# A change to a kernel

A Trainium2 kernel in raw Bass. Each change is traced through the code before it is run; then its result is given, and at the end why.

## The inputs

From the reference program:

~~~python
D_MODEL = 1024
BATCH = 1
SEQ = 512
DEPTH = 1
DEC_BATCH = 8
DEC_SEQ = 4
PAST_LEN = 1024
PAGE_SIZE = 128
D_MIX = D_MODEL
D_A = D_MIX // 4
G_A = 4
GD_A = D_A // G_A
CHUNK = 128
HEAD_DIM = 64
H_B = (D_MIX - D_A) // HEAD_DIM
D_B = H_B * HEAD_DIM
D_IN = 2 * D_A + 3 * D_B
DILATED = ((128, 1), (512, 4), (2048, 16))
WIN_MAX = max(w for w, _ in DILATED)
QBLK = 128
ROT_DIM = HEAD_DIM // 4
ROPE_THETA = 500000.0
PEER_HEADS = 8
N_KEYS = 128
N_EXPERTS = N_KEYS * N_KEYS
D_KEY = 256
DK_HALF = D_KEY // 2
TOPK = 16
TOK_BLK = 256
EPS = 1e-6
NEG = -1e30
kernel_name = "hybrid_gmlp_dilated_peer_step"
_drawn_inputs = setup_inputs
def setup_inputs(seed: int = 0) -> dict:
    key = jax.random.key(seed)
    ks = jax.random.split(key, 20)
    buf = min(WIN_MAX, PAST_LEN)
    f32 = jnp.float32
    nrm = lambda k, shape, sc: jax.random.normal(k, shape, f32) * sc
    return {
        "x_prompt": nrm(ks[0], (BATCH, SEQ, D_MODEL), 1.0),
        "x_sample": nrm(ks[1], (DEC_BATCH, DEC_SEQ, D_MODEL), 1.0),
        "cache_k_win": nrm(ks[2], (DEPTH, DEC_BATCH, buf, H_B, HEAD_DIM), 1.0),
        "cache_v_win": nrm(ks[3], (DEPTH, DEC_BATCH, buf, H_B, HEAD_DIM), 1.0),
        "attn_norm": 1.0 + nrm(ks[4], (DEPTH, D_MODEL), 0.02),
        "w_in": nrm(ks[5], (DEPTH, D_MODEL, D_IN), D_MODEL ** -0.5),
        "ln_v_g": 1.0 + nrm(ks[6], (DEPTH, D_A), 0.02),
        "ln_v_b": nrm(ks[7], (DEPTH, D_A), 0.02),
        "w_s": nrm(ks[8], (DEPTH, G_A, CHUNK, CHUNK), CHUNK ** -0.5),
        "b_s": 1.0 + nrm(ks[9], (DEPTH, G_A, CHUNK), 0.1),
        "w_out": nrm(ks[10], (DEPTH, D_MIX, D_MODEL), D_MIX ** -0.5),
        "ffn_norm": 1.0 + nrm(ks[11], (DEPTH, D_MODEL), 0.02),
        "peer_w_q": nrm(ks[12], (DEPTH, D_MODEL, PEER_HEADS * D_KEY), D_MODEL ** -0.5),
        "peer_sub_keys": nrm(ks[13], (DEPTH, PEER_HEADS, 2, N_KEYS, DK_HALF), DK_HALF ** -0.5),
        "peer_u": nrm(ks[14], (DEPTH, N_EXPERTS, D_MODEL), D_MODEL ** -0.5),
        "peer_v": nrm(ks[15], (DEPTH, N_EXPERTS, D_MODEL), 0.25),
        "final_norm": 1.0 + nrm(ks[16], (D_MODEL,), 0.02),
    }
def setup_inputs(seed=0):
    import zlib
    import numpy as np
    out = dict(_drawn_inputs(seed))
    spreads = {}
    factors = {'attn_norm': 2.829,
     'ln_v_g': 19.484,
     'ln_v_b': 20.205,
     'ffn_norm': 9.695,
     'final_norm': 23.367}
    for name, (base, spread) in spreads.items():
        noise = np.random.default_rng([zlib.crc32(name.encode()), seed]).standard_normal(out[name].shape)
        drawn = base * np.exp(spread * noise) if base else spread * noise
        out[name] = __import__('jax').numpy.asarray(drawn.astype(out[name].dtype))
    for name, factor in factors.items():
        out[name] = (out[name] * factor).astype(out[name].dtype)
    return out
~~~

## The kernel

This version passes the check below. Parts that the changes do not touch are left out, as marked.

~~~python
import math
from contextlib import ExitStack
import numpy as np
import concourse.bass as bass
from concourse import mybir
from concourse.alu_op_type import AluOpType as ALU
ACT = mybir.ActivationFunctionType
AX = mybir.AxisListType
F32 = mybir.dt.float32
U32 = mybir.dt.uint32
P = 128
D = 1024
KD = D // P
SEQ = 512
NB, NS = 8, 4
NSAMP = NB * NS
PAST = 1024
DA, DB, NH, HD = 256, 768, 12, 64
GA = 4
PAIRS = NH // 2
TOK = SEQ + NSAMP
TILES = [(t * P, P) for t in range(SEQ // P)] + [(SEQ, NSAMP)]
NT = len(TILES)
SAMP = NT - 1
HALF = DB // 2
CHUNKS = [("uv", 0, 2 * DA)] + [(n, 2 * DA + i * DB + j * HALF, HALF)
                                for i, n in enumerate("qkv") for j in range(2)]
# ... lines 28 to 36 left out
CG, NCG = 32, 3
OUT_COLS = ((0, 192), (192, 384), (384, 512))
GROWS = SROWS // NCG
HEADS = 8
# ... lines 41 to 63 stand in the diff
    with ctx:
        def sb(name, n, dt=F32):
            return ctx.enter_context(nc.sbuf_tensor(name, [P, n], dt))
        def sem(name):
            return ctx.enter_context(nc.semaphore(name))
        area_w = sb("area_w", 16384)
        area_r = sb("area_r", 14720)
        area_t = sb("area_t", KD * TOK)
        area_x = sb("area_x", NT * D)
        area_v = sb("area_v", 6400)
        area_c = sb("area_c", 3328)
        def cut(area, a, *dims):
            n = math.prod(dims)
            v = area[:, a:a + n]
            if len(dims) == 2:
                v = v.rearrange("p (a b) -> p a b", a=dims[0])
            if len(dims) == 3:
                v = v.rearrange("p (a b c) -> p a b c", a=dims[0], b=dims[1])
            return v
# ... lines 83 to 93 left out
        s_first = cut(area_w, RING * PIECE + D, HEADS, 2 * NKEYS)
        cand = cut(area_w, RING * PIECE + 3 * D, TOPK * TOPK)
        cand_left = cut(area_w, RING * PIECE + 3 * D + 256, TOPK * TOPK)
# ... lines 97 to 104 stand in the diff
        featT = cut(area_t, 0, KD, TOK)
        x_tile = [x_first] + [cut(area_x, t * D, D) for t in range(1, NT)]
        SR = 4
# ... lines 108 to 110 left out
        q_col_first = [cut(area_x, 2 * HALF + c * P, P) for c in range(2)]
        REST = TOK - P
        q_col_rest = [cut(area_x, c * REST, REST) for c in range(2)]
# ... lines 114 to 119 left out
        OROWS = (NCG - 1) * CG + GROWS
# ... lines 121 to 125 left out
        y_junk = cut(area_v, NT * D, D)
# ... lines 127 to 135 left out
        w_s32 = cut(area_c, 3232, GA * NS)
        blockm = cut(area_c, 3248, NSAMP)
# ... lines 138 to 143 stand in the diff
        ident = sb("ident", P)
        iota = sb("iota", TOPK)
        small = sb("small", 24)
        eps = sb("eps", 1)
        att = sb("att", 2 * SR * 4)
        s_left = sb("s_left", 2 * NKEYS)
        tops_all = sb("tops", SLOTS)
        tops = tops_all[:].rearrange("p (h k) -> p h k", h=HEADS)
        rt = sb("rt", 8 * TOPK)
        rtu = sb("rtu", 5 * TOPK, U32)
        eid = sb("eid", 2 * SLOTS, U32)
        eidx = sb("eidx", SLOTS)
        eidT = sb("eidT", 2 * SLOTS, U32)
        gate = sb("gate", SLOTS)
        gate_grp = sb("gate_grp", NSAMP)
        hid_two = sb("hid", 2 * SLOTS)
        hid = [hid_two[:, s * SLOTS:(s + 1) * SLOTS] for s in range(2)]
        val = [rt[:, c * TOPK:(c + 1) * TOPK] for c in range(2)]
        pick = [rt[:, (4 + c) * TOPK:(5 + c) * TOPK] for c in range(2)]
        top = rt[:, 6 * TOPK:7 * TOPK]
# ... lines 164 to 172 left out
        bank = [ctx.enter_context(nc.psum_tensor(f"bank{i}", [P, 2, 512], F32)) for i in range(4)]
        def half(i):
            return bank[i // 2][:, i % 2, :]
        def wide(i, n):
            return bank[i].rearrange("p a b -> p (a b)")[:, 0:n]
        acc = bank[0]
        x_cur = wide(1, D)
# ... lines 180 to 186 left out
        k_out, v_out, y_out = sem("k_out"), sem("v_out"), sem("y_out")
        dv = sem("dv")
        eps_set, summed, ln_stats, ln_root = sem("eps_set"), sem("summed"), sem("ln_stats"), sem("ln_root")
# ... lines 190 to 197 left out
        p_turned, pT_ready, pv_done, att_ready = sem("p_turned"), sem("pT_ready"), sem("pv_done"), sem("att_ready")
        o_copied, o_turned = sem("o_copied"), sem("o_turned")
        out_done, x2_ready, squared2, xn_ready = sem("out_done"), sem("x2_ready"), sem("squared2"), sem("xn_ready")
        xn_turned, xnT_ready = sem("xn_turned"), sem("xnT_ready")
        qz, wz = sem("qz"), sem("wz")
        q_done, q_copied = [sem(f"q_done{c}") for c in range(2)], [sem(f"q_copied{c}") for c in range(2)]
        s_done, s_ready = sem("s_done"), sem("s_ready")
# ... lines 205 to 210 stand in the diff
        samp_gates = sem("samp_gates")
        eid_ready, eidx_ready, eid_samp_ready = sem("eid_ready"), sem("eidx_ready"), sem("eid_samp_ready")
        eid_turned, eidT_ready = sem("eid_turned"), sem("eidT_ready")
        route_link = sem("route_link")
        acc_read, y_squared, y_ready = sem("acc_read"), sem("y_squared"), sem("y_ready")
        block = ctx.enter_context(nc.Block())
        NC = len(CHUNKS)
        UNITS = [(c, 0) for c in range(NC)] + [(c, t) for c in range(NC) for t in range(1, NT)]
# ... lines 219 to 255 left out
        def score_psum(u, n):
            return half(u % 2)[:, 0:n] if ATT[u][0] != "s" else wide(0, n)
# ... lines 258 to 271 stand in the diff
            sample = ATT[GROUP[i][0]][0] == "s"
# ... lines 273 to 282 stand in the diff
        def scores_through(i):
            return sum(len(ts) for _, ts in JOBS[:i + 1])
# ... lines 285 to 289 left out
        def wait_apart(engine, what, value):
            engine.wait_ge(what, value)
            engine.sem_inc(passed, 1)
        N_FIRST, N_CONST = 7, 1 + 2 * NB + 1 + 2
        @block.sync
        def _(sp):
# ... lines 296 to 390 left out
            for i in range(HEADS + 3, len(JOBS)):
                sp.wait_ge(q_done[1], i - 2)
                load_wq(wq_ring[(i - HEADS) % 3], JOBS[i][0], wq_again[(i - HEADS) % 3])
            sp.wait_ge(xn_ready, NT)
            sp.dma_start(gain[:], gains[2:3, :].broadcast_to([P, D])).then_inc(gain_in, 16)
            for t, (a, n) in enumerate(TILES):
                sp.wait_ge(y_ready, t + 1)
# ... lines 398 to 407 stand in the diff
        def _(pe):
            pe.wait_ge(ident_in, 16)
            def turn(out, src, n):
                return pe.transpose(out, src, ident[0:n, 0:n])
# ... lines 412 to 564 left out
            def project_out(t, c, tokens=0):
                a, n = TILES[t]
                v = 2 * t + c
                if v >= 2:
                    pe.wait_ge(x2_ready, v - 1)
                ps = half(4 + c)
                def w(k, lo, hi):
                    if t == 0:
# ... lines 573 to 578 stand in the diff
                    else:
                        for g, (lo, hi) in enumerate(OUT_COLS):
                            pe.matmul(ps[CG * g:CG * g + n, 0:hi - lo], featT[:, k, a:a + n],
                                      w(k, c * 512 + lo, c * 512 + hi), start=(k == 0), stop=False)
                if t > 0:
                    pe.wait_ge(x_in[t], 32)
                    for g, (lo, hi) in enumerate(OUT_COLS if t == SAMP else ((0, 512),)):
                        mm = pe.matmul(ps[CG * g:CG * g + n, 0:hi - lo], ident[0:n, 0:n],
                                       x_tile[t][0:n, c * 512 + lo:c * 512 + hi], start=False, stop=True)
                mm.then_inc(out_done, 1)
                weigh_first(tokens)
# ... lines 590 to 596 stand in the diff
                pe.wait_ge(xn_ready, t + 1)
                for i in range(2):
# ... lines 599 to 601 left out
                    for k in range(4):
# ... lines 603 to 609 stand in the diff
                if i < HEADS:
# ... lines 611 to 624 stand in the diff
                for c in range(2):
                    pe.wait_ge(q_copied[c], i + 1)
                for t in ts:
                    a, n = TILES[t]
                    k = score_at[t, h]
                    if k >= 2:
                        pe.wait_ge(s_ready, k - 1)
                    for c in range(2):
                        col = q_col_first[c] if i < HEADS else q_col_rest[c][:, a - first:a - first + n]
# ... lines 634 to 673 stand in the diff
            for u in range(NC + 2):
                if u < NC:
# ... lines 676 to 718 left out
            pe.wait_ge(gT_ready, NT)
# ... lines 720 to 756 stand in the diff
                return nc.scalar.activation(out, src, ACT.Copy, scale=scale)
            ssq, rms = small[:, 0:8], small[:, 8:16]
            def root(t, what, k, done):
                n = TILES[t][1]
                act.wait_ge(what, k + 1)
                nc.scalar.activation(rms[0:n, t:t + 1], ssq[0:n, t:t + 1], ACT.Sqrt, scale=1.0 / D,
                                     bias=eps[0:n, :]).then_inc(done, 1)
# ... lines 764 to 891 left out
            def square_x2(t):
# ... lines 893 to 896 left out
                nc.scalar.activation(xn_tile[t][0:n, :], x_tile[t][0:n, :], ACT.Square,
                                     accum_out=ssq[0:n, t:t + 1]).then_inc(summed, 1)
                root(t, summed, NT + t, squared2)
            def copy_xnT(t):
                a, n = TILES[t]
                for i in range(2):
                    act.wait_ge(xn_turned, 2 * t + i + 1)
# ... lines 904 to 916 stand in the diff
                    k = score_at[t, h]
                    act.wait_ge(s_done, k + 1)
                    copy(s_of(t, h), half(6 + k % 2)[0:TILES[t][1], 0:2 * NKEYS]).then_inc(s_ready, 1)
# ... lines 920 to 926 left out
            def exp_tops(t):
# ... lines 928 to 964 stand in the diff
            for u in range(NC):
# ... lines 966 to 993 left out
            def clear(g):
                copy(wd[g].rearrange("p (a b) -> p a b", a=KD), ident[:].unsqueeze(1).to_broadcast([P, KD, P]), 0.0).then_inc(wz, 1)
# ... lines 996 to 999 left out
            act.wait_ge(gated, NT)
# ... lines 1001 to 1013 stand in the diff
                    square_x2(t)
# ... lines 1015 to 1034 stand in the diff
            made_ops = [0]
            vec = nc.vector
            def then(ins):
                made_ops[0] += 1
                ins.then_inc(dv, 1)
                dve.wait_ge(dv, made_ops[0])
# ... lines 1041 to 1129 left out
            def add_x(t):
                n = TILES[t][1]
                for c in range(2):
                    dve.wait_ge(out_done, 2 * t + c + 1)
                    xh = x_tile[t][0:n, c * 512:(c + 1) * 512]
                    vec.tensor_tensor(xh, xh, half(4 + c)[0:n, :], ALU.add).then_inc(x2_ready, 1)
            def route(k):
                t, h = k // HEADS, k % HEADS
                n = TILES[t][1]
                def linked(j):
                    wait_apart(dve, route_link, k * LINKS + j)
                s_all = s_of(t, h)
# ... lines 1142 to 1149 stand in the diff
                yield
                linked(1)
# ... lines 1152 to 1154 left out
                ins.then_inc(route_link, 1)
# ... lines 1156 to 1195 left out
                ins = vec.tensor_tensor(hot[0:n], digits[0:n].unsqueeze(3).to_broadcast(four),
# ... lines 1197 to 1200 left out
                ins = vec.tensor_tensor(hot[0:n], hot[0:n], idfs[0:n].unsqueeze(2).to_broadcast(four), ALU.mult)
                ins.then_inc(route_link, 1)
                yield
                linked(11)
                vec.tensor_reduce(picks[0:n], hot[0:n], AX.X, ALU.add).then_inc(route_link, 1)
                yield
                linked(12)
# ... lines 1208 to 1217 stand in the diff
                m = SLOTS // GROUPS
                for g in range(GROUPS):
                    ins = vec.tensor_copy(dst[g * NSAMP:(g + 1) * NSAMP, 0:m], src[0:NSAMP, g * m:(g + 1) * m])
# ... lines 1221 to 1251 stand in the diff
                    for g in range(GROUPS):
                        ins = vec.tensor_copy(x_cur[g * NSAMP:(g + 1) * NSAMP, :], xn_tile[t][0:NSAMP, :])
# ... lines 1254 to 1264 stand in the diff
                    if next(links, SLOTS) == SLOTS:
                        break
            made_dots = [0]
            def dots_to(end):
# ... lines 1269 to 1297 stand in the diff
            norm_h(0)
            dve.wait_ge(first_in, 16 * N_FIRST)
            w3 = w_s.rearrange("p (g i) -> p g i", g=GA)
            vec.tensor_tensor(w3, w3, tril.unsqueeze(1).to_broadcast([P, GA, P]), ALU.mult).then_inc(ws_ready, 1)
# ... lines 1302 to 1369 left out
            attend(NG0, NG, experts_between)
# ... lines 1371 to 1405 stand in the diff
            def const(dst, src, landed):
                nc.gpsimd.dma_start(dst, src).then_inc(landed, 16)
# ... lines 1408 to 1422 left out
            const(snew[0:NCG * CG], snew_c, consts_in)
            def gather(ring, s, table, where, landed):
# ... lines 1425 to 1460 stand in the diff
def shape_tables():
    r = np.arange(P)
    ident = np.eye(P, dtype=np.float32)
# ... lines 1464 to 1485 left out
def kernel(x_prompt, x_sample, cache_k_win, cache_v_win, attn_norm, w_in, ln_v_g, ln_v_b, w_s, b_s, w_out,
# ... lines 1487 to 1491 left out
    arrays = dict(
        x_p=f(x_prompt)[0], x_s=f(x_sample).reshape(NSAMP, D),
        k_cache=f(cache_k_win)[0].reshape(NB, PAST, DB)[:, order].transpose(0, 2, 1),
        v_cache=f(cache_v_win)[0].reshape(NB, PAST, DB)[:, order],
# ... lines 1496 to 1502 stand in the diff
    nc = bacc.Bacc("TRN2", target_bir_lowering=False, num_devices=1)
# ... lines 1504 to 1512 left out
    y_p, y_s, k_p, v_p, k_s, v_s, gv_s = (got["out_" + name] for name in outs)
# ... lines 1514 to 1516 left out
~~~

## The check

Each version is built for the chip and then run in the instruction-level simulator with its race detector on. The run must end, and the outputs must be finite and agree with the reference within bounds. A version can fail by a data race, a semaphore race, a deadlock, NaN or inf, wrong values, a read of memory that it has not written, or a refusal by the build. The simulator fills memory that was never written with NaN and refuses most reads of bytes that still belong to an earlier tile. The race detector takes semaphore waits and drains, with what follows from them, as order. Queue order serves between TensorE's matmuls and transposes, except in the row-tile case below; on another engine it does not order a compute instruction's write after an earlier compute instruction's read, whatever the distance. It also counts as data races, when nothing orders them, two engines on one PSUM bank and 32-partition quadrant, reads included; two matmuls from different row tiles of one tiling mode into one bank and quadrant; and two Pool instructions in which different Q7 cores both read or both write the same 16 partitions, the cores being counted from each operand's start partition. A wait on an engine's compute instruction covers its earlier compute instructions. Most reads of SBUF or PSUM bytes last written under another tensor's name are refused, padding included.

## Change 1, to the kernel above

~~~diff
--- before.py
+++ after.py
@@ -41,23 +41,21 @@
 NKEYS = 128
 TOPK = 16
 SLOTS = HEADS * TOPK
-UR, VR = 6, 6
+UR, VR, XR = 6, 12, 6
+DG = 4
 RING = 3
 GROUPS = P // NSAMP
 LINKS = 12
 STEPS = [HEADS] * (NT - 1) + [HEADS // GROUPS]
 FIRST = [sum(STEPS[:t]) for t in range(NT)]
 NSTEP = sum(STEPS)
-DOTS_FIRST, DOTS_PROJ = 12, 68
-ROUTE_PROJ = {3: 2, 9: 3, 15: 4, 21: 5}
+DOTS_FIRST, DOTS_PROJ = 12, 76
+ROUTE_PROJ = {1: 2, 7: 3, 13: 4, 20: 5}
 ROUTE_ATT = {1: 6, 7: 7}
-ROUTE_STEP = ({g: [g + 2] for g in range(8, 14)} | {15: [16], 16: [17, 18]} | {g: [g + 2] for g in range(17, 24)}
-              | {g: [2 * g - 22, 2 * g - 21] for g in range(24, 31)})
+ROUTE_STEP = {g: [g + 2] for g in range(8, 24)} | {g: [2 * g - 22, 2 * g - 21] for g in range(24, 31)}
 TOPS_ATT = 16
-V_LEAD = 76
-EID_AT = 98
-EID_FIRST = 108
-def build(nc, x_p, x_s, k_cache, v_cache, gains, w_in, ln_gb, w_sT, b_sT, w_out, w_q, keysT, u_tab, v_tab,
+JOBS_AHEAD = 3
+def build(nc, x_p, x_s, k_cache, v_cache, gains, w_in, ln_gb, w_sT, b_sT, w_out, w_q, keysT, uv_tab,
           ident_c, logc_c, smask_c, snew_c, rope_c, iota_c, tril_c, blockm_c,
           y_p, y_s, k_p, v_p, k_s, v_s, gv_s):
     ctx = ExitStack()
@@ -97,8 +95,10 @@
         hot = cut(area_w, RING * PIECE + 3 * D + 512, 2 * TOPK * TOPK).rearrange("p (c i j) -> p c i j", c=2, i=TOPK)
         qT = cut(area_r, 0, PAIRS, TOK)
         kT = cut(area_r, PAIRS * TOK, PAIRS, TOK)
-        v_ring = [cut(area_r, s * D, D) for s in range(VR)]
         u_ring = [cut(area_r, 2 * PAIRS * TOK + s * D, D) for s in range(UR)]
+        v_ring = [cut(area_r, s * D, D) for s in range(VR - UR)] + u_ring
+        x_ring = ([cut(area_r, s * 2 * D, 2 * D) for s in range(XR // 2)]
+                  + [cut(area_r, 2 * PAIRS * TOK + s * 2 * D, 2 * D) for s in range(XR // 2)])
         keys = cut(area_r, 2 * PAIRS * TOK + UR * D, 2 * HEADS * NKEYS)
         h_stage = u_ring
         xn_first = u_ring[UR - 1]
@@ -138,6 +138,11 @@
         bs = cut(area_c, 3280, 2 * GA)
         lnst = cut(area_c, 3288, NT * 8)
         wd = [cut(area_c, g * D, D) for g in range(3)] + [cut(area_v, (NT - 1) * D, D)]
+        diag = [cut(area_c, s * P, P) for s in range(DG)]
+        eye_samp = cut(area_c, D, NSAMP)
+        w_col = cut(area_c, D + P, SLOTS)
+        bent = cut(area_c, D + 2 * P, SLOTS)
+        den = cut(area_v, (NT + 1) * D, NSTEP)
         eid_samp = cut(area_c, 3072, SLOTS)
         gate_samp = cut(area_c, 3200, SLOTS)
         gain = sb("gain", D)
@@ -205,6 +210,11 @@
         tops_exped = sem("tops_exped")
         u_landed = [sem(f"u_landed{s}") for s in range(UR)]
         v_landed = [sem(f"v_landed{s}") for s in range(VR)]
+        x_landed = [sem(f"x_landed{s}") for s in range(XR)]
+        x_free, hid_ready, bent_ready, col_ready, diag_ready = (sem("x_free"), sem("hid_ready"), sem("bent_ready"),
+                                                                sem("col_ready"), sem("diag_ready"))
+        head_exped, head_gated, summed_den = sem("head_exped"), sem("head_gated"), sem("summed_den")
+        eye_ready, numbered = sem("eye_ready"), sem("numbered")
         u_free, v_free = sem("u_free"), sem("v_free")
         gelu_done, w_ready, w_turned, wd_ready = sem("gelu_done"), sem("w_ready"), sem("w_turned"), sem("wd_ready")
         passed = sem("passed")
@@ -258,14 +268,15 @@
         U_OF = [SLOTS] * (NT - 1) + [SLOTS // GROUPS]
         U_END = [sum(U_OF[:t + 1]) for t in range(NT)]
         V_OF = [n for _, n in TILES]
-        V_END = [sum(V_OF[:t + 1]) for t in range(NT)]
-        NU, NV = U_END[-1], V_END[-1]
+        X_END = [U_END[t] - U_END[0] for t in range(NT)]
+        def x_slot(i):
+            return (i + 4) % XR
         def tile_of(i):
             return next(t for t in range(NT) if i < U_END[t])
-        N_REST_U = len(UNITS) - NC
         N_ITER = NG - NG0 + 3
+        ROOM = [1 if t == SAMP else {"uv": 10, "q": 6, "k": 6, "v": 8}[CHUNKS[c][0]] for c, t in UNITS[NC:]]
         def dots_by_unit(u):
-            return DOTS_FIRST + (DOTS_PROJ - DOTS_FIRST) * (u - NC + 1) // N_REST_U
+            return DOTS_FIRST + (DOTS_PROJ - DOTS_FIRST) * sum(ROOM[:u - NC + 1]) // sum(ROOM)
         def dots_in_group(i, j):
             if not NG0 <= i < NG:
                 return 0
@@ -273,10 +284,13 @@
             before = i + 1 < NG and ATT[GROUP[i + 1][0]][0] == "s"
             if j == 0:
                 return 2 if sample else 1
-            return 3 if before else 0
+            return 2 if before else 0
         JOBS = [(h, [0]) for h in range(HEADS)] + [(h, list(range(1, NT))) for h in range(HEADS)]
         SCORED = [(t, h) for h, ts in JOBS for t in ts]
         score_at = {th: i for i, th in enumerate(SCORED)}
+        def job_part(j):
+            i, p = HEADS + JOBS_AHEAD + j // TOPK, {3: 0, 8: 1, 13: 2}.get(j % TOPK)
+            return (i, p) if p is not None and i < len(JOBS) else None
         def job_tokens(i):
             ts = JOBS[i][1]
             return TILES[ts[0]][0], sum(TILES[t][1] for t in ts)
@@ -398,10 +412,8 @@
                 if t < SAMP:
                     sp.dma_start(y_p[a:a + n, :], x_tile[t][0:n, :]).then_inc(y_out, 16)
                 else:
-                    for g in range(GROUPS):
-                        sp.dma_start(y_s.rearrange("(m g) d -> g m d", g=GROUPS)[g],
-                                     x_tile[t][CG * g:CG * g + NSAMP // GROUPS, :]).then_inc(y_out, 16)
-            sp.wait_ge(y_out, 16 * (NT - 1 + GROUPS))
+                    sp.dma_start(y_s, x_tile[t][0:n, :]).then_inc(y_out, 16)
+            sp.wait_ge(y_out, 16 * NT)
             sp.wait_ge(k_out, 16 * 2 * NT)
             sp.wait_ge(v_out, 16 * (NT + 1))
         @block.tensor
@@ -573,6 +585,8 @@
                         return w_o_half[k // (KD // 2)][:, k % (KD // 2), lo:hi]
                     return w_o_cols[c][:, k, lo - c * 512:hi - c * 512]
                 for k in range(KD):
+                    if k == KD // 2:
+                        weigh_first(tokens)
                     if t < SAMP:
                         mm = pe.matmul(ps[0:n, :], featT[:, k, a:a + n], w(k, c * 512, (c + 1) * 512),
                                        start=(k == 0), stop=(t == 0 and k == KD - 1))
@@ -590,7 +604,7 @@
             made = [0]
             def weigh_first(n):
                 for j in range(made[0], made[0] + n):
-                    weigh(0, j)
+                    weigh(j)
                 made[0] += n
             def turn_xn(t):
                 n = TILES[t][1]
@@ -603,7 +617,10 @@
                         f = (i * 4 + k) * P
                         mm = turn(half(6 + i)[:, k * P:k * P + n], xn_tile[t][0:n, f:f + P], n)
                     mm.then_inc(xn_turned, 1)
-            def queries(i, tokens=(0, 0)):
+            def queries(i, tokens=0):
+                for c in range(2):
+                    half_queries(i, c, tokens)
+            def half_queries(i, c, tokens=0):
                 h = JOBS[i][0]
                 a, n = job_tokens(i)
                 w = wq_first[h] if i < HEADS else wq_ring[(i - HEADS) % 3]
@@ -611,14 +628,15 @@
                     pe.wait_ge(wq_in[h], 16)
                 else:
                     pe.wait_ge(wq_again[(i - HEADS) % 3], 16 * ((i - HEADS) // 3 + 1))
-                for c in range(2):
-                    if i >= 1:
-                        pe.wait_ge(q_copied[c], i)
-                    for k in range(KD):
-                        mm = pe.matmul(half(4 + c)[:, 0:n], w[:, k, c * P:(c + 1) * P], featT[:, k, a:a + n],
-                                       start=(k == 0), stop=(k == KD - 1))
-                    mm.then_inc(q_done[c], 1)
-                    weigh_first(tokens[c])
+                if i >= 1:
+                    pe.wait_ge(q_copied[c], i)
+                for k in range(KD):
+                    mm = pe.matmul(half(4 + c)[:, 0:n], w[:, k, c * P:(c + 1) * P], featT[:, k, a:a + n],
+                                   start=(k == 0), stop=(k == KD - 1))
+                    if k == KD - 1:
+                        mm.then_inc(q_done[c], 1)
+                    if k % 4 == 3:
+                        weigh_first(tokens)
             def key_scores(i):
                 h, ts = JOBS[i]
                 first = TILES[ts[0]][0]
@@ -634,40 +652,35 @@
                         ps = half(6 + k % 2)[0:n, c * NKEYS:(c + 1) * NKEYS]
                         mm = pe.matmul(ps, col, keys[:, (2 * h + c) * NKEYS:(2 * h + c + 1) * NKEYS], start=True, stop=True)
                     mm.then_inc(s_done, 1)
-            def turn_eid(t):
-                pe.wait_ge(eidx_ready, HEADS * (t + 1))
-                if t >= 1:
-                    pe.wait_ge(eidT_ready, t)
-                    pe.wait_ge(s_ready, HEADS * NT)
+            def turn_eid():
+                pe.wait_ge(eidx_ready, HEADS)
                 turn(half(6)[:, 0:P], eidx[:], P).then_inc(eid_turned, 1)
-            def turn_weights(t):
-                pe.wait_ge(w_ready, t + 1)
-                if t >= 1:
-                    pe.wait_ge(wd_ready, t)
-                turn(half(7)[:, 0:P], hid[t % 2], P).then_inc(w_turned, 1)
+            def turn_weights():
+                pe.wait_ge(w_ready, 1)
+                turn(half(7)[:, 0:P], hid[0], P).then_inc(w_turned, 1)
             def start_sum(t):
                 n = TILES[t][1]
                 if t >= 1:
                     pe.wait_ge(acc_read, t)
                 for c in range(2):
-                    if t < SAMP:
-                        pe.matmul(acc[0:n, c, :], ident[0:n, 0:n], x_tile[t][0:n, c * 512:(c + 1) * 512],
-                                  start=True, stop=False, skip_group_check=True)
-                    else:
-                        rows = ident[0:n, 0:n].rearrange("p (m g) -> p g m", g=GROUPS)
-                        for g in range(GROUPS):
-                            pe.matmul(acc[CG * g:CG * g + n // GROUPS, c, :], rows[:, g],
-                                      x_tile[t][0:n, c * 512:(c + 1) * 512], start=True, stop=False, skip_group_check=True)
-                pe.wait_ge(wd_ready, t + 1)
-            def weigh(t, j):
-                i = (V_END[t - 1] if t else 0) + j
-                s, c, g = i % VR, j // GROUPS, j % GROUPS
-                m = CG if t < SAMP else NSAMP // GROUPS
-                pe.wait_ge(v_landed[s], 16 * (i // VR + 1))
+                    pe.matmul(acc[0:n, c, :], ident[0:n, 0:n], x_tile[t][0:n, c * 512:(c + 1) * 512],
+                              start=True, stop=False, skip_group_check=True)
+            def weigh(j):
+                s, c, g = j % VR, j // GROUPS, j % GROUPS
+                pe.wait_ge(v_landed[s], 16 * (j // VR + 1))
                 for e in range(2):
-                    mm = pe.matmul(acc[CG * g:CG * g + m, e, :], wd[g][:, c * CG:c * CG + m],
+                    mm = pe.matmul(acc[CG * g:CG * g + CG, e, :], wd[g][:, c * CG:c * CG + CG],
                                    v_ring[s][:, e * 512:(e + 1) * 512], start=False, stop=False, skip_group_check=True)
                 mm.then_inc(v_free, 1)
+            def add_slot(t, j):
+                i = X_END[t - 1] + j
+                s, n = x_slot(i), TILES[t][1]
+                pe.wait_ge(x_landed[s], 16 * (i // XR + 1))
+                pe.wait_ge(diag_ready, i + 1)
+                for c in range(2):
+                    mm = pe.matmul(acc[0:n, c, :], diag[i % DG][:, 0:n], x_ring[s][:, D + c * 512:D + (c + 1) * 512],
+                                   start=False, stop=False, skip_group_check=True)
+                mm.then_inc(x_free, 1)
             def q_of(i):
                 return q_stage_first[i % 2] if i < 2 else q_stage[i % 3]
             turn_h(0)
@@ -720,37 +733,38 @@
             pe.wait_ge(proj_read, len(UNITS))
             attend(NG0, NG)
             pe.wait_ge(att_ready, len(ATT))
-            turn_eid(0)
+            turn_eid()
             pe.wait_ge(w_out_again[0], 16)
             project_out(1, 0)
-            turn_weights(0)
-            pe.wait_ge(eidT_ready, 1)
+            turn_weights()
             start_sum(0)
+            pe.wait_ge(wd_ready, 1)
             pe.wait_ge(w_out_again[1], 16)
-            project_out(1, 1, 8)
+            project_out(1, 1, 4)
             for t in range(2, NT + 1):
                 if t < NT:
-                    project_out(t, 0, 8)
-                    project_out(t, 1, 8)
+                    project_out(t, 0, 4)
+                    project_out(t, 1, 4)
                 turn_xn(t - 1)
+                weigh_first(4)
             pe.wait_ge(xnT_ready, 2 * NT)
             pe.wait_ge(x2_ready, 2 * NT)
-            queries(HEADS, (4, 4))
-            for i in range(HEADS, len(JOBS)):
-                if i + 1 < len(JOBS):
-                    queries(i + 1, (4, 4 * ((i + 1) % HEADS in (5, 7))))
-                key_scores(i)
-            weigh_first(EID_FIRST - made[0])
-            turn_eid(1)
+            queries(HEADS, 4)
+            for i in range(HEADS + 1, HEADS + JOBS_AHEAD):
+                queries(i, 4)
+                key_scores(i - 1)
+            key_scores(HEADS + JOBS_AHEAD - 1)
             weigh_first(V_OF[0] - made[0])
             for t in range(1, NT):
-                if t < SAMP:
-                    turn_weights(t)
                 start_sum(t)
-                for j in range(V_OF[t]):
-                    weigh(t, j)
-                    if 1 <= t < SAMP - 1 and j == EID_AT:
-                        turn_eid(t + 1)
+                for j in range(U_OF[t]):
+                    add_slot(t, j)
+                    if t == 1 and job_part(j):
+                        i, p = job_part(j)
+                        if p < 2:
+                            half_queries(i, p)
+                        else:
+                            key_scores(i)
         @block.scalar
         def _(act):
             def copy(out, src, scale=1.0):
@@ -904,13 +918,15 @@
                     src = half(6 + i).rearrange("p (k n) -> p k n", k=4)[:, :, 0:n]
                     copy(featT[:, 4 * i:4 * i + 4, a:a + n], src).then_inc(xnT_ready, 1)
             def copy_q(i):
+                for c in range(2):
+                    copy_half_q(i, c)
+            def copy_half_q(i, c):
                 n = job_tokens(i)[1]
-                for c in range(2):
-                    act.wait_ge(q_done[c], i + 1)
-                    if i >= 1:
-                        act.wait_ge(s_done, scores_through(i - 1))
-                    dst = q_col_first[c] if i < HEADS else q_col_rest[c][:, 0:n]
-                    copy(dst, half(4 + c)[:, 0:n]).then_inc(q_copied[c], 1)
+                act.wait_ge(q_done[c], i + 1)
+                if i >= 1:
+                    act.wait_ge(s_done, scores_through(i - 1))
+                dst = q_col_first[c] if i < HEADS else q_col_rest[c][:, 0:n]
+                copy(dst, half(4 + c)[:, 0:n]).then_inc(q_copied[c], 1)
             def copy_s(i):
                 h, ts = JOBS[i]
                 for t in ts:
@@ -928,37 +944,50 @@
                 n = TILES[t][1]
                 act.wait_ge(route_link, (t + 1) * HEADS * LINKS)
                 nc.scalar.activation(tops[0:n], tops[0:n], ACT.Exp).then_inc(tops_exped, 1)
-            def gelu(t):
-                act.wait_ge(u_free, UR + U_END[t])
-                m = U_OF[t]
-                nc.scalar.activation(hid[t % 2][:, 0:m], hid[t % 2][:, 0:m], ACT.Gelu).then_inc(gelu_done, 1)
-            def copy_weights(t):
-                if t < SAMP:
-                    act.wait_ge(w_turned, t + 1)
+            def exp_head(k):
+                h = k % HEADS
+                act.wait_ge(route_link, (k + 1) * LINKS)
+                nc.scalar.activation(tops[:, h, :], tops[:, h, :], ACT.Exp,
+                                     accum_out=den[:, k - HEADS:k - HEADS + 1]).then_inc(head_exped, 1)
+            def gelu():
+                act.wait_ge(u_free, UR + SLOTS)
+                nc.scalar.activation(hid[0], hid[0], ACT.Gelu).then_inc(gelu_done, 1)
+            def copy_weights():
+                act.wait_ge(w_turned, 1)
+                act.wait_ge(wz, GROUPS)
+                for g in range(GROUPS):
+                    ins = copy(wd[g][:, 0:D:CG + 1], half(7)[:, CG * g:CG * (g + 1)])
+                ins.then_inc(wd_ready, 1)
+            def weigh_slot(t, j):
+                i = X_END[t - 1] + j
+                eye = ident[:] if t < SAMP else eye_samp
+                g = gate[:, j:j + 1] if t < SAMP else gate_grp[:, j:j + 1]
+                act.wait_ge(hid_ready, i + 1)
+                nc.scalar.activation(bent[:, j:j + 1], hid[t % 2][:, j:j + 1], ACT.Gelu).then_inc(bent_ready, 1)
+                if t < SAMP and j % TOPK == 0:
+                    act.wait_ge(head_gated, FIRST[t] - HEADS + j // TOPK + 1)
+                if t == SAMP and j == 0:
+                    act.wait_ge(samp_gates, 1)
+                act.wait_ge(bent_ready, i + 1)
+                copy(w_col[:, j:j + 1], g, bent[:, j:j + 1]).then_inc(col_ready, 1)
+                if i >= DG:
+                    act.wait_ge(x_free, i - DG + 1)
+                act.wait_ge(col_ready, i + 1)
+                copy(diag[i % DG][:, 0:TILES[t][1]], eye, w_col[:, j:j + 1]).then_inc(diag_ready, 1)
+            def read_sum(t):
+                n = TILES[t][1]
+                if t == 0:
+                    act.wait_ge(v_free, VR + V_OF[0])
                 else:
-                    act.wait_ge(w_ready, t + 1)
-                act.wait_ge(wz, GROUPS)
-                if t >= 1:
-                    act.wait_ge(v_free, VR + V_END[t - 1])
-                for g in range(GROUPS):
-                    if t < SAMP:
-                        ins = copy(wd[g][:, 0:D:CG + 1], half(7)[:, CG * g:CG * (g + 1)])
-                    else:
-                        m = NSAMP // GROUPS
-                        src = wT_final.rearrange("p (m g) -> p g m", g=GROUPS)[:, g]
-                        ins = copy(wd[g][:, 0:m * (CG + 1):CG + 1], src)
-                ins.then_inc(wd_ready, 1)
-            def read_sum(t):
-                n = P
-                act.wait_ge(v_free, VR + V_END[t])
+                    act.wait_ge(x_free, X_END[t])
                 copy(x_tile[t][0:n, :], acc[0:n].rearrange("p a b -> p (a b)")).then_inc(acc_read, 1)
             def square_y(t):
                 act.wait_ge(acc_read, t + 1)
-                nc.scalar.activation(y_junk, x_tile[t], ACT.Square, accum_out=ssq[:, t:t + 1]).then_inc(summed, 1)
+                n = TILES[t][1]
+                nc.scalar.activation(y_junk[0:n, :], x_tile[t][0:n, :], ACT.Square, accum_out=ssq[0:n, t:t + 1]).then_inc(summed, 1)
                 act.wait_ge(summed, 2 * NT + t + 1)
-                nc.scalar.activation(rms[:, t:t + 1], ssq[:, t:t + 1], ACT.Sqrt, scale=1.0 / D,
-                                     bias=eps[:]).then_inc(y_squared, 1)
-            wT_final = hid[0][:, NSAMP:2 * NSAMP]
+                nc.scalar.activation(rms[0:n, t:t + 1], ssq[0:n, t:t + 1], ACT.Sqrt, scale=1.0 / D,
+                                     bias=eps[0:n, :]).then_inc(y_squared, 1)
             act.wait_ge(eps_set, 1)
             square(0)
             copy_turned(0)
@@ -1001,13 +1030,13 @@
             clear(2)
             clear(3)
             attend(NG0, NG)
-            gelu(0)
+            gelu()
             act.wait_ge(pv_done, len(ATT))
             act.wait_ge(v_out, 16 * (NT + 1))
             act.wait_ge(masked, len(ATT))
             clear(0)
             clear(1)
-            copy_weights(0)
+            copy_weights()
             for t in range(1, NT + 1):
                 if t < NT:
                     read_out(t)
@@ -1015,20 +1044,34 @@
                 if t >= 2:
                     copy_xnT(t - 1)
             copy_q(HEADS)
-            for i in range(HEADS, len(JOBS)):
-                copy_s(i)
-                if i + 1 < len(JOBS):
-                    copy_q(i + 1)
+            for i in range(HEADS + 1, HEADS + JOBS_AHEAD):
+                copy_q(i)
+                copy_s(i - 1)
+            copy_s(HEADS + JOBS_AHEAD - 1)
+            exp_head(HEADS)
+            exp_head(HEADS + 1)
+            read_sum(0)
+            for g in range(GROUPS):
+                ins = copy(eye_samp[CG * g:CG * (g + 1), :], ident[CG * g:CG * (g + 1), CG * g:CG * (g + 1)])
+            ins.then_inc(eye_ready, 1)
             for t in range(1, NT):
-                if t < SAMP:
-                    exp_tops(t)
-                if t == SAMP - 1:
-                    exp_tops(SAMP)
-                gelu(t)
-                read_sum(t - 1)
-                copy_weights(t)
-                square_y(t - 1)
-            read_sum(SAMP)
+                for j in range(U_OF[t]):
+                    if t == SAMP and j == 0:
+                        act.wait_ge(eye_ready, 1)
+                    weigh_slot(t, j)
+                    if t == 1 and j >= 1 and job_part(j - 1):
+                        i, p = job_part(j - 1)
+                        if p < 2:
+                            copy_half_q(i, p)
+                        else:
+                            copy_s(i)
+                    if j == 5:
+                        square_y(t - 1)
+                    if j % TOPK == 1 and HEADS + 2 <= FIRST[t] + j // TOPK + 1 < HEADS * SAMP:
+                        exp_head(FIRST[t] + j // TOPK + 1)
+                    if t == SAMP - 1 and j == SLOTS - TOPK + 4:
+                        exp_tops(SAMP)
+                read_sum(t)
             square_y(SAMP)
         @block.vector
         def _(dve):
@@ -1142,8 +1185,6 @@
                 sc = [s_all[:, c * NKEYS:(c + 1) * NKEYS] for c in range(2)]
                 sl = [s_left[0:n, c * NKEYS:(c + 1) * NKEYS] for c in range(2)]
                 wait_apart(dve, s_ready, score_at[t, h] + 1)
-                if 1 <= t < SAMP and h == 0:
-                    dve.wait_ge(eid_turned, t)
                 for c in range(2):
                     ins = vec.max(val[c][0:n, 0:8], sc[c])
                 ins.then_inc(route_link, 1)
@@ -1208,10 +1249,15 @@
                 def number(dst):
                     return vec.scalar_tensor_tensor(out=dst, in0=pick[0][0:n, :], scalar=float(NKEYS), in1=pick[1][0:n, :],
                                                     op0=ALU.mult, op1=ALU.add)
-                if t < SAMP:
+                if t == 0:
+                    e = top[0:n, :]
+                    number(e).then_inc(numbered, 1)
+                    wait_apart(dve, numbered, h + 1)
+                    vec.tensor_scalar(eid[0:n, h * TOPK:(h + 1) * TOPK], e, 2.0, None, ALU.mult).then_inc(eid_ready, 1)
+                    vec.tensor_scalar(eidx[0:n, h * TOPK:(h + 1) * TOPK], e, 2.0, 1.0, ALU.mult, ALU.add).then_inc(eidx_ready, 1)
+                elif t < SAMP:
                     a = (t % 2) * SLOTS + h * TOPK
                     number(eid[0:n, a:a + TOPK]).then_inc(eid_ready, 1)
-                    number(eidx[0:n, h * TOPK:(h + 1) * TOPK]).then_inc(eidx_ready, 1)
                 else:
                     number(eid_samp[0:n, h * TOPK:(h + 1) * TOPK]).then_inc(eid_samp_ready, 1)
             def to_groups(dst, src):
@@ -1221,31 +1267,36 @@
                 return ins
             def finish_gates(t):
                 n = TILES[t][1]
-                dve.wait_ge(tops_exped, t + 1)
+                dve.wait_ge(tops_exped, 1 if t == 0 else 2)
                 out = (gate[0:n, :] if t < SAMP else gate_samp[0:n, :]).rearrange("p (h k) -> p h k", h=HEADS)
                 then(vec.tensor_reduce(den8[0:n, :], tops[0:n], AX.X, ALU.add))
                 then(vec.reciprocal(rden8[0:n, :], den8[0:n, :]))
                 then(vec.tensor_tensor(out, tops[0:n], rden8[0:n, :].unsqueeze(2).to_broadcast([n, HEADS, TOPK]), ALU.mult))
                 if t == SAMP:
-                    then(to_groups(gate_grp, gate_samp))
-            def copy_eidT(t):
-                dve.wait_ge(eid_turned, t + 1)
-                if t >= 2:
-                    dve.wait_ge(v_free, VR + V_END[t - 2])
-                vec.tensor_copy(eidT[:, (t % 2) * SLOTS:(t % 2 + 1) * SLOTS], half(6)[:, 0:P]).then_inc(eidT_ready, 1)
+                    to_groups(gate_grp, gate_samp).then_inc(samp_gates, 1)
+            def finish_head(k):
+                t, h = k // HEADS, k % HEADS
+                d = den[:, k - HEADS:k - HEADS + 1]
+                dve.wait_ge(head_exped, k - HEADS + 1)
+                if k >= 2 * HEADS:
+                    dve.wait_ge(col_ready, (k - 2 * HEADS + 1) * TOPK)
+                vec.reciprocal(d, d).then_inc(summed_den, 1)
+                wait_apart(dve, summed_den, k - HEADS + 1)
+                vec.tensor_scalar(gate[:, h * TOPK:(h + 1) * TOPK], tops[:, h, :], d, None, ALU.mult).then_inc(head_gated, 1)
+            def copy_eidT():
+                dve.wait_ge(eid_turned, 1)
+                vec.tensor_copy(eidT[:, 0:SLOTS], half(6)[:, 0:P]).then_inc(eidT_ready, 1)
             def sample_indices():
                 dve.wait_ge(eid_samp_ready, HEADS)
                 a = (SAMP % 2) * SLOTS
                 ins = to_groups(eid[:, a:a + NSAMP], eid_samp)
                 then(ins)
                 dve.sem_inc(eid_ready, STEPS[SAMP])
-            def sample_indices_turned():
-                a = (SAMP % 2) * SLOTS
-                dve.wait_ge(v_free, VR + V_END[SAMP - 2])
-                vec.transpose(eidT[:, a:a + NSAMP], eid[:, a:a + NSAMP]).then_inc(eidT_ready, 1)
             def set_x(t):
                 if t >= 1:
-                    dve.wait_ge(u_free, UR + U_END[t - 1])
+                    dve.wait_ge(u_free, UR + SLOTS)
+                if t >= 2:
+                    dve.wait_ge(hid_ready, X_END[t - 1])
                 if t < SAMP:
                     ins = vec.tensor_copy(x_cur, xn_tile[t])
                 else:
@@ -1254,11 +1305,7 @@
                 then(ins)
             def routings(ks):
                 for k in ks:
-                    if k % HEADS == 0 and 2 * HEADS <= k:
-                        finish_gates(k // HEADS - 1)
                     yield from route(k)
-                    if k == HEADS * NT - 1:
-                        finish_gates(SAMP)
                     yield
             def go_on(links, n=HEADS * NT * LINKS):
                 for _ in range(n):
@@ -1269,29 +1316,28 @@
                 while made_dots[0] < end:
                     i = made_dots[0]
                     made_dots[0] += 1
-                    t, s = tile_of(i), i % UR
-                    j = i - (U_END[t - 1] if t else 0)
-                    if t >= 2 and j == 0:
-                        dve.wait_ge(w_turned, t - 1)
+                    s = i % UR
                     dve.wait_ge(u_landed[s], 16 * (i // UR + 1))
                     vec.tensor_tensor_reduce(out=u_ring[s], in0=u_ring[s], in1=x_cur, scale=1.0, scalar=0.0,
                                              op0=ALU.mult, op1=ALU.add,
-                                             accum_out=hid[t % 2][:, j:j + 1]).then_inc(u_free, 1)
-            def weights(t):
-                dve.wait_ge(gelu_done, t + 1)
-                m = U_OF[t]
-                g = gate[:] if t < SAMP else gate_grp[:]
-                if t < SAMP:
-                    vec.tensor_tensor(hid[t % 2], hid[t % 2], g, ALU.mult).then_inc(w_ready, 1)
-                else:
-                    then(vec.tensor_tensor(hid[0][:, 0:m], hid[0][:, 0:m], g, ALU.mult))
-                    vec.transpose(hid[0][:, m:2 * m], hid[0][:, 0:m]).then_inc(w_ready, 1)
+                                             accum_out=hid[0][:, i:i + 1]).then_inc(u_free, 1)
+            def dot(t, j):
+                i = X_END[t - 1] + j
+                s = x_slot(i)
+                dve.wait_ge(x_landed[s], 16 * (i // XR + 1))
+                u = x_ring[s][:, 0:D]
+                vec.tensor_tensor_reduce(out=u, in0=u, in1=x_cur, scale=1.0, scalar=0.0, op0=ALU.mult, op1=ALU.add,
+                                         accum_out=hid[t % 2][:, j:j + 1]).then_inc(hid_ready, 1)
+            def weights():
+                dve.wait_ge(gelu_done, 1)
+                vec.tensor_tensor(hid[0], hid[0], gate[:], ALU.mult).then_inc(w_ready, 1)
             def finish_y(t):
-                s = rstd[:, t:t + 1]
+                n = TILES[t][1]
+                s, y = rstd[0:n, t:t + 1], x_tile[t][0:n, :]
                 dve.wait_ge(gain_in, 48)
                 dve.wait_ge(y_squared, t + 1)
-                then(vec.reciprocal(s, rms[:, t:t + 1]))
-                vec.scalar_tensor_tensor(out=x_tile[t], in0=x_tile[t], scalar=s, in1=gain[:],
+                then(vec.reciprocal(s, rms[0:n, t:t + 1]))
+                vec.scalar_tensor_tensor(out=y, in0=y, scalar=s, in1=gain[0:n, :],
                                          op0=ALU.mult, op1=ALU.mult).then_inc(y_ready, 1)
             vec.memset(eps[:], EPS).then_inc(eps_set, 1)
             dve.wait_ge(gain_in, 16)
@@ -1371,35 +1417,36 @@
             dots_to(SLOTS)
             dve.wait_ge(pv_done, len(ATT))
             dve.sem_inc(v_free, VR)
-            copy_eidT(0)
-            weights(0)
+            copy_eidT()
+            weights()
             for t in range(1, NT):
                 norm_x2(t)
             dve.wait_ge(xn_ready, 2)
             set_x(1)
             go_on(routings([HEADS, HEADS + 1]))
+            dve.wait_ge(w_turned, 1)
+            finish_head(HEADS)
+            finish_head(HEADS + 1)
             for t in range(1, NT):
                 for h in range(STEPS[t]):
                     g = FIRST[t] + h
                     ks = ROUTE_STEP.get(g, [])
                     links = routings(ks)
                     for i in range(TOPK):
-                        dots_to(g * TOPK + i + 1)
+                        dot(t, h * TOPK + i)
+                        if i == 3 and HEADS + 2 <= g + 1 < HEADS * SAMP:
+                            finish_head(g + 1)
+                        if g == HEADS * SAMP - 1 and i == 8:
+                            finish_gates(SAMP)
                         if i >= TOPK - LINKS - 1:
                             go_on(links, len(ks))
                     go_on(links)
-                    if t >= 2 and h == 1:
-                        finish_y(t - 2)
-                    if t < SAMP and h == 6:
-                        copy_eidT(t)
+                    if h == 1:
+                        finish_y(t - 1)
                     if g == 30:
                         sample_indices()
                 if t < SAMP:
                     set_x(t + 1)
-                weights(t)
-                if t == SAMP - 1:
-                    sample_indices_turned()
-            finish_y(SAMP - 1)
             finish_y(SAMP)
         @block.gpsimd
         def _(pool):
@@ -1425,36 +1472,35 @@
                 nc.gpsimd.indirect_dma_start(
                     out=ring[s], out_offset=None, in_=table,
                     in_offset=bass.IndirectOffsetOnAxis(ap=where, axis=0)).then_inc(landed[s], 16)
+            single = uv_tab.rearrange("e (two d) -> (e two) d", two=2)
             def gather_u(i):
-                t = tile_of(i)
-                j = i - (U_END[t - 1] if t else 0)
-                if j % TOPK == 0:
+                if i % TOPK == 0:
                     pool.wait_ge(eid_ready, i // TOPK + 1)
                 pool.wait_ge(u_free, i + 1)
+                gather(u_ring, i % UR, single, eid[:, i:i + 1], u_landed)
+            def gather_v(j):
+                if j == 0:
+                    pool.wait_ge(eidT_ready, 1)
+                pool.wait_ge(v_free, j + 1)
+                tok = (j % GROUPS) * NSAMP + j // GROUPS
+                gather(v_ring, j % VR, single, eidT[:, tok:tok + 1], v_landed)
+            def gather_both(t, j):
+                i = X_END[t - 1] + j
+                if j % TOPK == 0:
+                    pool.wait_ge(eid_ready, U_END[t - 1] // TOPK + j // TOPK + 1)
+                if i < XR:
+                    pool.wait_ge(v_free, V_OF[0] + 2 * i + 2)
+                else:
+                    pool.wait_ge(x_free, i - XR + 1)
                 a = (t % 2) * SLOTS + j
-                gather(u_ring, i % UR, u_tab, eid[:, a:a + 1], u_landed)
-            def gather_v(t, j):
-                i = (V_END[t - 1] if t else 0) + j
-                if j == 0:
-                    pool.wait_ge(eidT_ready, t + 1)
-                pool.wait_ge(v_free, i + 1)
-                tok = (j % GROUPS) * NSAMP + j // GROUPS if t < SAMP else j
-                a = (t % 2) * SLOTS + tok
-                gather(v_ring, i % VR, v_tab, eidT[:, a:a + 1], v_landed)
+                gather(x_ring, x_slot(i), uv_tab, eid[:, a:a + 1], x_landed)
             for i in range(U_END[0]):
                 gather_u(i)
-            for j in range(V_LEAD):
-                gather_v(0, j)
-            def lead(j):
-                return V_LEAD + (V_OF[0] - V_LEAD) * j // SLOTS
-            for t in range(NT):
-                for j in range(V_OF[t]):
-                    if t + 1 < SAMP:
-                        gather_u(U_END[t] + j)
-                    elif t + 1 == SAMP and j % 2 == 0 and j // 2 < U_OF[SAMP]:
-                        gather_u(U_END[t] + j // 2)
-                    for i in range(lead(j), lead(j + 1)) if t == 0 else [j]:
-                        gather_v(t, i)
+            for j in range(V_OF[0]):
+                gather_v(j)
+            for t in range(1, NT):
+                for j in range(U_OF[t]):
+                    gather_both(t, j)
 def counts_log(dist, reach):
     c = sum(((dist >= 0) & (dist <= w // d * d) & (dist % d == 0) & reach).astype(np.int64) for w, d in BRANCHES)
     return np.where(c > 0, np.log(np.maximum(c, 1)), NEG).astype(np.float32)
@@ -1496,7 +1542,7 @@
         gains=np.stack([f(attn_norm)[0], f(ffn_norm)[0], f(final_norm)]),
         w_in=f(w_in)[0], ln_gb=np.stack([f(ln_v_g)[0], f(ln_v_b)[0]]),
         w_sT=f(w_s)[0].transpose(0, 2, 1), b_sT=f(b_s)[0].T, w_out=f(w_out)[0], w_q=f(peer_w_q)[0],
-        keysT=f(peer_sub_keys)[0].reshape(2 * HEADS * NKEYS, P).T, u_tab=f(peer_u)[0], v_tab=f(peer_v)[0],
+        keysT=f(peer_sub_keys)[0].reshape(2 * HEADS * NKEYS, P).T, uv_tab=np.concatenate([f(peer_u)[0], f(peer_v)[0]], axis=1),
         **tables)
     outs = dict(y_p=(SEQ, D), y_s=(NSAMP, D), k_p=(SEQ, DB), v_p=(SEQ, DB), k_s=(NSAMP, DB), v_s=(NSAMP, DB),
                 gv_s=(NSAMP, DA))
~~~

### Trace

1. Hunks in order.
   - Constants: `UR, VR, XR = 6, 12, 6`, `DG = 4`, `DOTS_PROJ = 76`, new route tables.
   - Views: `v_ring` extends over `u_ring`; `x_ring` has six 2D-wide slots in `area_r`; `diag`, `eye_samp`, `w_col`, `bent` lie in `area_c`; `den` lies in `area_v`.
   - Semaphores: `x_landed`, `x_free`, `hid_ready`, `bent_ready`, `col_ready`, `diag_ready`, `head_exped`, `head_gated`, `summed_den`, `eye_ready`, `numbered`.
   - Dot schedule, `job_part`, and one sample store on sync.
   - TensorE: `weigh` for tile 0 only, `add_slot` for the rest, split queries.
   - ScalarE: `weigh_slot`, `exp_head`, `read_sum`.
   - VectorE: doubled indices, `finish_head`, `dot`.
   - Pool: `gather_both`. Host: `uv_tab`.

2. Are the new rings in bounds? 2·6·544 = 6528. `x_ring` 0–2 cover 0–6144, and 3–5 cover 6528–12672. `keys` starts at 6528 + 6144 = 12672. `den` is 6144 + 34 = 6178 of 6400. `w_col` ends at 1280 and `bent` at 1408, inside `wd[1]`. All fit, with no overlap on `keys`.

3. Can a tile-0 gather into `v_ring` slots 6–11 overwrite a dot still running in `u_ring`? `dve.sem_inc(v_free, VR)` is no completion signal for the dots. But `gather_v` at j = 0 waits `eidT_ready`, set by `copy_eidT`, a VectorE instruction after every dot; a wait on it covers the earlier ones. Pool is in order, so later gathers inherit it. Closed.

4. Handover from v slots to x slots. `x_slot(0)` = 4, columns 8576–10624, which is `u_ring[2..3]` = `v_ring[8..9]`. Their last tokens are j = 116, 117 (116 % 12 = 8). `pool.wait_ge(v_free, V_OF[0] + 2 * i + 2)` gives 130, and 130 − 12 = 118 tokens weighed. For i = 2, slot 0 holds v 0 and 1, tokens 120 and 121; the wait of 134 means 122 weighed. For i = 5, slot 3 holds v 6 and 7, tokens 126 and 127; the wait of 140 means all 128. Every wait matches exactly.

5. Reuse after that. At i = 6 Pool waits `x_free` ≥ 1. `add_slot` increments it after `diag_ready`, which follows ScalarE's `hid_ready` wait, so both the dot's in-place write and TensorE's read are finished. `x_landed[s]` asks for 16·(i // 6 + 1): i = 0 wants 16, i = 6 wants 32, and the last, i = 415, sits in slot 5 wanting 16·70. Consistent.

6. `diag` lies over `wd[0]`, and `eye_samp`, `w_col` and `bent` over `wd[1]`. Are tile-0 weights still being read when these are written? ScalarE runs `read_sum(0)` first, waiting `v_free` ≥ 140, so all weigh matmuls are done. Later, `if i >= DG: act.wait_ge(x_free, i - DG + 1)` protects each diag slot. Rewriting `w_col[:, j]` a tile later follows an `x_free` that implies its old reader ended; `bent` is covered by `col_ready`. No open hazard.

7. Does the arithmetic agree? The table is `[u | v]`, viewed as 2e and 2e+1. Tile 0 writes `eid` = 2e and `eidx` = 2e+1, with `numbered` between; `gather_both` uses e on the full-row table. For tiles 1–3, `diag` is the identity times gate·gelu, so `diag.T @ v` scales each token's row. For the sample, `eye_samp[32g+tok, tok]` = 1 and 128 partitions contract to 32 rows, summing the four groups; `acc[0:32]` and `y_s` follow token order. `finish_y` uses n rows, so stale rows 32–127 are not touched. The values are right.

8. Gates. `exp_head(k)` for 8 and 9 runs before the loop; then `j % TOPK == 1` gives k = 10 at tile 1 j = 17, up to 31. `finish_head(10)` runs at g = 9, i = 3, needing `head_exped` 3; ScalarE reaches j = 17 needing only `hid_ready` 18. Route 10 ran in step 8. `weigh_slot` at j = 16 of tile 1 wants `head_gated` 2, given before the loop. Overwriting a gate of the previous tile waits `col_ready` ≥ (k − 15)·16, well behind the dots. `tops`: route 39 (head 7) starts in g = 30 after route 38, while `finish_head(31)` is issued at i = 3 before `go_on`; route waits cover it. `exp_tops(SAMP)` at j = 116 comes after the `head_gated` 24 wait at j = 112, and all routes ended in g = 30. `tops_exped` then reaches 2, as `finish_gates(SAMP)` expects. Holds.

9. Could the interleaved jobs deadlock? Job 11: TensorE queries after slots 3 and 8, scores after 13. ScalarE copies after `weigh_slot` 4, 9, 14. Score k = 22 waits `s_ready` 21, which needs ScalarE past slot 14; that needs `x_free` 11, already met, and `hid_ready` 15, whose gather needs `x_free` 9. `copy_half_q` asks `scores_through(10)` = 20, already done. VectorE's route 11 (needing `s_ready` 21) begins at slot 19, after ScalarE can copy job 11 from slot 14. Job 15: score at slot 77, route 15 at slot 83. Weight reload for job 11 waits `q_done[1]` 9. No cycle.

10. PSUM. `half(6)` is read by `copy_eidT` and next written by `turn_xn(1)`, which waits `xn_ready` 2, from VectorE after that copy. The dropped `eidT_ready` wait is thus replaced. `half(7)` is guarded by `wd_ready` before weighing. `acc`: `start_sum(t)` waits `acc_read`. `x_cur` is rewritten after `hid_ready` reaches `X_END[t-1]`. No two engines meet unordered there.

11. Index buffers. Tile 3 writes `eid` columns 128–255 from g = 22, long after tile 1's gathers landed. `sample_indices` writes 0–31 after g = 30 and adds 2, reaching 34 for `eid_ready`; the waits are 33 and 34. `hid[0]` for tile 2 follows `w_turned`, waited on by VectorE. `hid[1]` for tile 3 is protected through `x_landed`.

12. Token count: 8 + 48 + 16 + 48 = 120, then `weigh_first` adds 8. The dot schedule reaches slot 32 near rest unit 8 with route 2 begun at 1, slot 48 at 16 with 7, and slot 64 at 22 with 13; the lead is no shorter than in the old table, if those keys count rest units. The attention loop's consumption, `s_of` and `x_first` are in left-out lines, so their aliasing cannot be confirmed.

13. Operand legality: `copy(..., scale=bent[:, j:j+1])` uses a per-partition scale, which the Trainium skill's ScalarE page allows as a [128,1] pointer. `dot` has only one PSUM input. About twenty semaphores are added; the total is not printed.

14. Weighing. No fault was found. The riskiest access is the first `gather_both` into rows still holding tile-0 v data, closed by `pool.wait_ge(v_free, V_OF[0] + 2 * i + 2)`. What remains is unseen aliasing and the hidden route pacing in attention. The forecast is a pass.

Verdict before the run: it passes the check (chance of passing: 77 in 100).

### Result

The version deadlocked.

~~~text
DeadlockException: Deadlock detected!
simulate(): machine quiescent with 22 timeline(s) still parked — deadlock:
  Core 0: PE waits for ACT, ACT waits for PE.
  Core 0: PE is stuck at I-2550 (Matmult, kernel.py:653): s_ready (Sem179) is 8 and must be >= 9. ACT I-5367 (Activation, kernel.py:771) would add 1, but comes 3 instructions after I-5362, where ACT is stuck; 31 more instructions would add to it.
  Core 0: ACT is stuck at I-5362 (Activation, kernel.py:771): s_done (Sem178) is 10 and must be >= 12. PE I-2551 (Matmult, kernel.py:653) would add 1, but comes 1 instruction after I-2550, where PE is stuck; 29 more instructions would add to it.
  Core 0: PL is stuck at I-13492 (RegisterMove, just before kernel.py:1472): v_free (Sem216) is 116 and must be >= 117. PE I-2563 (Matmult, kernel.py:672) would add 1, but comes 10 instructions after I-2550, where PE is stuck; 23 more instructions would add to it.
  Core 0: DVE is stuck at I-9850 (EventSemaphore, just before kernel.py:1189): s_ready (Sem179) is 8 and must be >= 9. ACT I-5367 (Activatio
~~~

## Trying a fix

TensorE runs `key_scores(8)`. Score 10 must wait for `s_ready` 9, since `k >= 2` asks for `k - 1`. ScalarE has supplied only 8, all from tile 0. The first `copy_s(8)` would supply the ninth, but the new loop from `HEADS + 1` puts `copy_q(9)` first. Its `copy_half_q` waits for `scores_through(8)` = 8 + 4 = 12 on `s_done`, which stands at 10 because scores 10 and 11 are unissued. Each engine needs the other's later work; Pool and DVE are stuck behind them. The DVE line is cut. The old loop issued `copy_s(i)` before `copy_q(i + 1)`. A repair must empty job 8's banks before overwriting its query columns. Lowering the `s_done` wait would expose those columns, so the calls are swapped. This also mends job 10; the slot loop already keeps that order.

~~~diff
--- before.py
+++ after.py
@@ -1046,6 +1046,6 @@
             copy_q(HEADS)
             for i in range(HEADS + 1, HEADS + JOBS_AHEAD):
+                copy_s(i - 1)
                 copy_q(i)
-                copy_s(i - 1)
             copy_s(HEADS + JOBS_AHEAD - 1)
             exp_head(HEADS)
~~~

With `copy_s(8)` first, `s_ready` climbs while `key_scores(8)` runs, `s_done` reaches 12, and `copy_q(9)` proceeds; job 10 repeats the pattern. `queries(9)` needs only `copy_q(8)`, and `queries(10)` only `copy_q(9)`, so no new cycle appears. The patch adds no count or space. The deadlock kept the combined gathers, diagonal weighing and head gates from running, so a hidden race or left-out alias there is the main risk. Their printed waits agree, which favours a pass. Chance of passing: 72 in 100.

The patched version passed the check.

The run confirms that the swapped loop ends and its outputs agree; the patched version was not run on a chip. The patch cures the cycle and gives up no part of change 1. The forecast's "`queries(9)` needs only `copy_q(8)`" is false, and so is its twin for `queries(10)`: both also wait for `wq_again` and, through `weigh_first`, for `v_landed`. The first loads that `wq_again` counts are issued in left-out lines; that the patched run ended shows that these waits were met.

## Why change 1 failed

The deciding rule is in the code: the query copy needs all four preceding scores, and only two PSUM halves serve them, so the third needs an earlier score copied. The Trainium skill's PSUM page supplies strict FIFO for ScalarE and program order for matmuls. Before change 1 the same waits were safe because each `copy_s(i)` came ahead of `copy_q(i + 1)`. A chip would hang on the same waits (not run).

The trace in hindsight. Step 9 went wrong. It concluded "No cycle" after examining jobs 11 and 15, where ScalarE uses `job_part`, and said "`copy_half_q` asks `scores_through(10)` = 20, already done". Jobs 8 to 10, the loop before the slots, were never run by hand, although the ScalarE hunk printed `copy_q(i)` followed by `copy_s(i - 1)` in place of the old order.

The printed lines `act.wait_ge(s_done, scores_through(i - 1))` and `pe.wait_ge(s_ready, k - 1)` were enough to find it on the first trip, i = 9. Step 8 leaned on the same unchecked point, taking routes 8 and 9 as completed; route 8 itself needs `s_ready` 9. Its "needing only `hid_ready` 18" is also false: `weigh_slot` at slot 17 waits for `x_free` 14 too, and `copy_s(11)`, which ScalarE runs before it, waits for `s_done` 24. The deadlock does not come from these waits.

Step 12's count of 120 is right: at the stop 72 + 32 = 104 tokens were weighed, and 12 more make `v_free` 116. The other recounted numbers, for jobs 11 and 15 and for `eid_ready` 33 and 34, hold. Step 12 was wrong that the lead is no shorter than in the old table. If the keys of `ROUTE_PROJ` count rest units, the old schedule has asked for 64 dots at unit 25, ten after route 4 begins at 15, and the new one at unit 22, nine after 13. The deadlock does not come from this, and the patched version passed with that shorter lead.

To carry over. When a change swaps two copies on an in-order engine, run the first trip of that loop against its partner engine: a copy that waits for a whole batch of scores must not precede the copies that free the two PSUM halves the batch needs.
